# A change to a kernel

A Trainium2 kernel in raw Bass. Each change is traced through the code before it is run; then its result is given, and at the end why.

## The inputs

From the reference program:

~~~python
D_MODEL = 1024
BATCH = 1
SEQ = 1024
DEPTH = 1
CHUNK = 64
LEFT_CHUNKS = 8
BAND = (LEFT_CHUNKS + 1) * CHUNK
ATT_HEADS = 8
ATT_HEAD_DIM = 64
ATT_WIDTH = ATT_HEADS * ATT_HEAD_DIM
MAX_REL_DIST = 128
SGU_CHUNK = 128
SGU_GROUPS = 4
SGU_WIDTH = 512
SGU_GROUP_DIM = SGU_WIDTH // SGU_GROUPS
N_BRANCHES = 2
IN_WIDTH = 3 * ATT_WIDTH + 2 * SGU_WIDTH + N_BRANCHES * D_MODEL
D_FF = -(-(8 * D_MODEL) // (3 * 256)) * 256
EPS = 1e-6
_first_inputs = first_inputs
_narrow_inputs = first_inputs
D_PLE = 256
M_HEADS = 4
M_HEAD_DIM = 128
M_WIDTH = M_HEADS * M_HEAD_DIM
M_CONV = 5
M_CHUNK = 64
N_GATE = 4 * M_HEADS
A_HEADS = 8
A_KV_HEADS = 2
A_HEAD_DIM = 64
A_WIDTH = A_HEADS * A_HEAD_DIM
A_KV_WIDTH = A_KV_HEADS * A_HEAD_DIM
A_GROUP = A_HEADS // A_KV_HEADS
WINDOW = 128
A_BLOCK = 128
MIX_WIDTH = M_WIDTH + A_WIDTH
IN_WIDTH_2 = 4 * M_WIDTH + N_GATE + A_WIDTH + 2 * A_KV_WIDTH
D_FF_2 = ((-(-8 * D_MODEL // 3) + 255) // 256) * 256
ALPHA = (2 * DEPTH) ** 0.25
KW = 16
def setup_inputs(seed=0):
    out = dict(first_inputs(seed))
    for name, value in second_inputs(seed + 1).items():
        if name != "x":
            out[name + "_2"] = value
    for name, value in third_inputs(seed + 2).items():
        if name != "x":
            out[name + "_3"] = value
    return out
def setup_inputs(seed=0):
    import zlib
    import numpy as np
    out = dict(_drawn_inputs(seed))
    spreads = {}
    factors = {'conv_b_2': 35.832}
    for name, (base, spread) in spreads.items():
        noise = np.random.default_rng([zlib.crc32(name.encode()), seed]).standard_normal(out[name].shape)
        drawn = base * np.exp(spread * noise) if base else spread * noise
        out[name] = __import__('jax').numpy.asarray(drawn.astype(out[name].dtype))
    for name, factor in factors.items():
        out[name] = (out[name] * factor).astype(out[name].dtype)
    return out
~~~

## The kernel

This version passes the check below. Parts that the changes do not touch are left out, as marked.

~~~python
from contextlib import ExitStack, contextmanager
import numpy as np
import concourse.bass as bass
from concourse import mybir
F32 = mybir.dt.float32
F32R = mybir.dt.float32r
ALU = mybir.AluOpType
ACT = mybir.ActivationFunctionType
P = 128
TOK = 1024
HALF = 512
D = 1024
KT = D // P
TT = TOK // P
# ... lines 15 to 21 left out
class Turns:
    def __init__(self, engine):
        self.engine, self.base, self.per, self.reg, self.start = engine, {}, {}, None, {}
        self.turn = self.block = 0
    def count(self, name):
        n = self.base.get(name, 0)
        return n if self.reg is None or not self.per.get(name) else self.reg * self.per[name] + n
    def next(self, name):
        self.base[name] = self.base.get(name, 0) + 1
        return self.count(name)
# ... lines 32 to 34 left out
    def loop(self, times, **per):
        first, turn, block = dict(self.base), self.turn, self.block
# ... lines 37 to 45 left out
class Chain:
    def __init__(self, engine, sem):
        self.engine, self.sem, self.n, self.waited = engine, sem, 0, 0
    def link(self, instruction):
        instruction.then_inc(self.sem, 1)
        self.n += 1
        return instruction
    def sync(self):
        if self.n > self.waited:
            self.engine.wait_ge(self.sem, self.n)
            self.waited = self.n
    def reset(self):
        self.sync()
        if self.n:
            self.engine.sem_clear(self.sem)
        self.n = self.waited = 0
PARAMS = [("norm_mix", 8), ("b_gate", 16), ("norm_ffn", 8), ("norm_final", 8),
          ("heads", 52), ("gate_b", 1), ("sink", 8),
          ("ln1_g", 8), ("ln1_b", 8), ("ln2_g", 8), ("ln2_b", 8),
          ("ln3_g", 8), ("glu", 136), ("b_z", 4), ("cln_g", 4), ("cln_b", 4),
          ("pw_b", 4), ("gn_conv", 4), ("pairs", 20), ("final_g", 8),
          ("eps6", 1), ("eps5", 1)]
# ... lines 68 to 75 left out
HEAD_PAR = 2 * (TAPS + 1) + 1
FFN_TILES = 22
FFN_PAIRS = FFN_TILES // 2
# ... lines 79 to 84 stand in the diff
REACH = CONV_TAPS // 2
GLU_PAR = CONV_TAPS + 3
TAPS_BY_GLU = 12
# ... lines 88 to 91 left out
def keys_1(p):
    first = max(0, p - 4)
    return first * P, (p + 1 - first) * P, ATT_BIAS_1 - (p + 1 - first) * P
def keys_2(p):
    first, last = max(0, p - 1), min(TT - 1, p + 1)
    return first * P, (last + 1 - first) * P, (first - p + 1) * P
# ... lines 98 to 101 left out
def mixer_program(nc, x_t, blocks, n_blocks, params, consts, bias_1, bias_2, bias_3, sgu_rows, sgu_w, p_t,
                  out_t):
    with ExitStack() as ctx:
        def at(name, kib, shape, dtype=F32):
            return nc.alloc_sbuf_tensor_at(name, shape, dtype, offset=RESERVED + int(kib * 1024))
        ctx.enter_context(nc.sbuf_tensor("arena", [P, 52 * 1024 - 256], F32))
        raw = at("raw", 0, [P, 2, 1024])
        w_hi = at("w_hi", 8, [P, 2, 8, P], F32R)
        w_lo = at("w_lo", 16, [P, 2, 8, P], F32R)
# ... lines 111 to 115 left out
        ident = at("ident", 202.125, [P, P])
        mean_w = at("mean_w", 202.625, [P, P])
# ... lines 118 to 166 left out
        before = at("before", 193.75, [64, TT])
# ... lines 168 to 180 left out
        local = attention_buffers("local_", 120, 151, 182.25, 3 * P)
        local.q_t = at("local_queries", 124, [P, TOK])
        local.k_t = conv_in[:, 1, 4:TOK + 4]
# ... lines 184 to 192 stand in the diff
            q_t=at("near_q_t", 140.625, [P, TOK]), k_t=at("near_k_t", 144.625, [P, TOK]),
            v_tok=at("near_v_tok", 148.625, [P, TT, P]), v_t=at("near_v_t", 156.625, [P, TOK]),
            scores=at("near_scores", 164.625, [P, 2, 2, 384]), probs=at("near_probs", 152.625, [P, 2, 2, 384]),
# ... lines 196 to 201 left out
        q_bias = at("q_bias", 203.6875, [P, HEAD_PAIRS])
# ... lines 203 to 206 left out
        z_conv = [at(f"z_conv{j}", kib, [P, TOK])[:, :] for j, kib in enumerate((140.625, 144.625, 148.625, 188.625))]
        conv_rstd = at("conv_rstd", 160.625, [P, TOK])
        conv_square = at("conv_square", 164.625, [P, 2, TOK])
        c_hi = [at(f"c_hi{j}", kib, [P, TOK], F32R)[:, :] for j, kib in enumerate((164.625, 168.625, 156.625, 192.625))]
# ... lines 211 to 217 left out
        acc_all = ctx.enter_context(nc.psum_tensor("acc", [P, 4 * TOK], F32))
        acc = [acc_all[:, s * TOK:(s + 1) * TOK] for s in range(2)]
        turned = [acc_all[:, 2 * TOK + b * HALF:2 * TOK + (b + 1) * HALF] for b in range(3)]
        att_out = acc_all[:, 2 * TOK + 3 * HALF:4 * TOK]
        def sem(name):
            return ctx.enter_context(nc.semaphore(name))
        raw_in = [sem("raw_in0"), sem("raw_in1")]
        hi_split, w_split, w_used = sem("hi_split"), sem("w_split"), sem("w_used")
        acc_full = [sem("acc_full0"), sem("acc_full1")]
        acc_free = [sem("acc_free0"), sem("acc_free1")]
        x_in = [sem(f"x_in{k}") for k in range(KT)]
        const_in, x_back, bias_in, sgu_in = sem("const_in"), sem("x_back"), sem("bias_in"), sem("sgu_in")
        mask_in, p_in, group_in, stored = sem("mask_in"), sem("p_in"), sem("group_in"), sem("stored")
        rows_ready, hi_ready, lo_ready = sem("rows_ready"), sem("hi_ready"), sem("lo_ready")
        squared, square_used = sem("squared"), sem("square_used")
        sum_ready, centred = sem("sum_ready"), sem("centred")
        exp_done, p_ready, first_scored = sem("exp_done"), sem("p_ready"), sem("first_scored")
        turned_full, turned_copied, pv_done = sem("turned_full"), sem("turned_copied"), sem("pv_done")
        zero_ready, sgu_w_ready = sem("zero_ready"), sem("sgu_w_ready")
        var_ready, std_ready, ln_ready = sem("var_ready"), sem("std_ready"), sem("ln_ready")
        rows_done, soft_ready, cols_ready = sem("rows_done"), sem("soft_ready"), sem("cols_ready")
        ends_in, cols_made, cols_exp, chunk_full = sem("ends_in"), sem("cols_made"), sem("cols_exp"), sem("chunk_full")
        k_made, v_made, past_full, past_made = sem("k_made"), sem("v_made"), sem("past_full"), sem("past_made")
        q_exp = sem("q_exp")
        head_ready, r_out, r_in = sem("head_ready"), sem("r_out"), sem("r_in")
        conv_summed, conv_ready = sem("conv_summed"), sem("conv_ready")
# ... lines 244 to 249 stand in the diff
            return par[:, COL[name] + k:COL[name] + k + 1]
        block = ctx.enter_context(nc.Block())
        def claim(e, t):
            s = t.turn % 2
            if t.some(f"acc{s}"):
                e.wait_ge(acc_free[s], t.count(f"acc{s}"))
            return s
        def await_acc(e, t):
            s = t.turn % 2
            e.wait_ge(acc_full[s], t.next(f"acc{s}"))
            t.turn += 1
            return s
        def pass_acc(t, turns=1):
            for _ in range(turns):
                t.next(f"acc{t.turn % 2}")
                t.turn += 1
# ... lines 266 to 268 left out
        def take_block(pe, t):
            pe.wait_ge(w_split, t.next("block"))
            t.block += 1
            return (t.block - 1) % 2
# ... lines 273 to 275 left out
        def product(pe, t, pieces, fresh, parts_from=None):
            s = claim(pe, t)
            last = len(pieces) - 1
            for n, (slot, tile, hi, lo) in enumerate(pieces):
                if parts_from is not None:
                    pe.wait_ge(lo_ready, parts_from + n + 1)
                for m, (w, part) in enumerate(((w_hi, hi), (w_hi, lo), (w_lo, hi))):
                    for half in range(2):
                        c = slice(half * HALF, (half + 1) * HALF)
                        ins = pe.matmul(acc[s][:, c], w[:, slot, tile, :], part[:, c],
                                        start=(n == 0 and m == 0), stop=(n == last and m == 2))
                        if fresh and n == 0 and m == 0 and half == 0:
                            ins.then_inc(w_used, 1)
            ins.then_inc(acc_full[s], 1)
            t.next(f"acc{s}")
            t.turn += 1
        def feature_block(pe, t, parts_from=None):
            slot = take_block(pe, t)
            product(pe, t, [(slot, k, x_hi[:, k, :], x_lo[:, k, :]) for k in range(KT)], True, parts_from)
        def block_part(pe, t, slot, s, first, after):
            for k in range(first, after):
                for m, (w, part) in enumerate(((w_hi, x_hi), (w_hi, x_lo), (w_lo, x_hi))):
                    for half in range(2):
# ... lines 299 to 301 left out
                        if k == 0 and m == 0 and half == 0:
                            ins.then_inc(w_used, 1)
            if after == KT:
                ins.then_inc(acc_full[s], 1)
        def feature_pair(pe, t, parts_from):
# ... lines 307 to 311 left out
            def tile_of(b, k):
                for m, (w, part) in enumerate(((w_hi, x_hi), (w_hi, x_lo), (w_lo, x_hi))):
                    for half in range(2):
                        c = slice(half * HALF, (half + 1) * HALF)
                        ins = pe.matmul(acc[accs[b]][:, c], w[:, slots[b], k, :], part[:, k, c],
                                        start=(k == 0 and m == 0), stop=(k == KT - 1 and m == 2))
                        if (b, k, m, half) in ((0, 0, 0, 0), (1, KT - 1 - PAIR_LAG, 0, 0)):
                            ins.then_inc(w_used, 1)
# ... lines 320 to 330 left out
        def skip_block(pe, t):
            slot, s = take_block(pe, t), claim(pe, t)
            pe.matmul(acc[s][:, 0:P], w_hi[:, slot, 0, :], x_hi[:, 0, 0:P], start=True, stop=True).then_inc(w_used, 1)
        def turn_tiles(pe, t, source):
            s = claim(pe, t)
            for i in range(TT):
# ... lines 337 to 348 stand in the diff
                pe.wait_ge(squared, t.next("squared"))
                for half in range(2):
                    c = slice(half * HALF, (half + 1) * HALF)
                    ins = pe.matmul(acc[s][:, c], mean_w[:, :], square[:, k % 2, c],
# ... lines 353 to 358 left out
        def split_hi(act, t, source, hi):
            act.activation(hi, source, ACT.Copy).then_inc(hi_ready, 1)
            t.next("hi_ready")
        def split_lo(dve, t, source, hi, lo):
            dve.wait_ge(hi_ready, t.next("hi_ready"))
            dve.tensor_tensor(lo, source, hi.bitcast(F32), ALU.subtract).then_inc(lo_ready, 1)
            t.next("lo_ready")
        def mean_of_sum(pe, t):
            pe.wait_ge(sum_ready, t.next("sum_ready"))
            s = claim(pe, t)
            for half in range(2):
                c = slice(half * HALF, (half + 1) * HALF)
                ins = pe.matmul(acc[s][:, c], mean_w[:, :], rstd[:, c], start=True, stop=True)
            ins.then_inc(acc_full[s], 1)
            take_turn(pe, t)
# ... lines 374 to 389 stand in the diff
                    t.next("squared")
        def inverse_root(act, ch, out, source, eps, scale=1.0):
            ch.link(act.activation(out, source, ACT.Ln, bias=col(eps), scale=scale))
# ... lines 393 to 398 left out
        def square_to_sum(act, t, k):
            if k == 2 or k >= 4:
                t.next("square_used")
            if k >= 2:
                act.wait_ge(square_used, t.count("square_used"))
            act.activation(square[:, k % 2, :], h[:, k, :], ACT.Square).then_inc(squared, 1)
# ... lines 405 to 413 stand in the diff
                    else:
# ... lines 415 to 420 stand in the diff
                    act.wait_ge(hi_ready, t.count("hi_ready"))
                first = not rows and not t.some("acc0")
                for k in range(KT):
                    if first:
                        act.wait_ge(x_in[k], 16)
                    if rows:
                        s = t.turn % 2
                        pass_acc(t)
                        act.wait_ge(acc_free[s], t.count(f"acc{s}"))
# ... lines 430 to 435 stand in the diff
                if mode == "out":
                    act.dma_start(out_t[k * P:(k + 1) * P, :], out_rows[:, k, :]).then_inc(stored, 16)
                    continue
                if mode == "hold":
                    squares(act, t, k, row, col(beta, k))
                    if k % 2 == 0:
                        act.activation(h[:, k, :], row, ACT.Identity, bias=col(beta, k)).then_inc(hi_ready, 1)
# ... lines 443 to 446 left out
                if beta is not None:
                    ch.link(act.activation(row, row, ACT.Identity, bias=col(beta, k)))
                    ch.sync()
                if mode == "keep":
                    ch.link(act.activation(h[:, k, :], row, ACT.Copy, scale=ALPHA))
                split_hi(act, t, row, x_hi[:, k, :])
                t.next("lo_ready")
            if mode in ("split", "keep"):
                act.wait_ge(lo_ready, t.count("lo_ready"))
        def sum_tiles(dve, t, ch, centre, rows):
            for k in range(KT + 1):
                if rows and k < KT:
                    s = await_acc(dve, t)
# ... lines 460 to 463 left out
                if not centre:
# ... lines 465 to 467 left out
                if centre and rows:
                    done = t.turn - 1 if k == KT else t.turn - 2
                    dve.wait_ge(acc_free[done % 2], t.count(f"acc{done % 2}"))
                if j > 1:
                    ch.sync()
                    if not centre:
                        dve.wait_ge(square_used, t.count("square_used"))
                new = h[:, j, :] if centre else square[:, j % 2, :]
                old = rstd[:, :] if j > 1 else h[:, 0, :] if centre else square[:, 0, :]
# ... lines 477 to 479 left out
                elif centre:
                    ch.link(ins)
# ... lines 482 to 488 stand in the diff
                s = await_acc(dve, t)
                for k in range(KT):
                    t.next("squared")
                    if k < KT - 1:
                        t.next("square_used")
                    ins = dve.tensor_tensor(h[:, k, :], h[:, k, :], acc[s], ALU.subtract)
# ... lines 495 to 500 stand in the diff
                    if k >= 2 and k % 2 == 0 and mode == "hold":
                        dve.wait_ge(hi_ready, t.next("hi_ready"))
                    if k >= 3 and k % 2 and mode == "hold":
                        ch.sync()
                    if k >= 2 and mode in ("split", "keep"):
                        dve.wait_ge(lo_ready, t.count("lo_ready"))
                    row = out_rows[:, k, :] if mode == "out" else normed[:, k % 2, :]
                    dve.scalar_tensor_tensor(out=row, in0=h[:, k, :], scalar=col(gain, k), in1=rstd[:, :],
                                             op0=ALU.mult, op1=ALU.mult).then_inc(rows_ready, 1)
                if k >= 1 and mode == "hold":
                    made = t.next("squared")
                    if k < KT:
                        t.next("square_used")
# ... lines 514 to 519 stand in the diff
                dve.wait_ge(hi_ready, t.next("hi_ready"))
                ch.sync()
        def expect_parts(t, n):
# ... lines 523 to 526 left out
            return before
        def await_parts(pe, t, n):
            for _ in range(n):
# ... lines 530 to 536 stand in the diff
            def score(p):
                first, count, _ = keys(p)
                if joint:
                    s = claim(pe, t)
                    take_turn(pe, t)
                    for side in range(2):
                        ins = pe.matmul(acc[s][:, side * HALF:side * HALF + count],
                                        a.q_t[rows_of(side), p * P:(p + 1) * P],
                                        a.k_t[rows_of(side), first:first + count], start=True, stop=True)
# ... lines 546 to 548 left out
                for _ in range(2):
                    slots.append(claim(pe, t))
                    take_turn(pe, t)
                for c0 in range(0, count, 512):
                    c1 = min(count, c0 + 512)
                    for side in range(2):
                        ins = pe.matmul(acc[slots[side]][:, c0:c1], a.q_t[rows_of(side), p * P:(p + 1) * P],
                                        a.k_t[rows_of(side), first + c0:first + c1], start=True, stop=True)
                        if c1 == count:
                            ins.then_inc(acc_full[slots[side]], 1)
            def turn_probs(p):
                count = keys(p)[1]
# ... lines 561 to 571 left out
                if count > HALF:
# ... lines 573 to 575 left out
            def weigh_values(p):
                first, count, _ = keys(p)
                tiles = -(-count // P)
                if p == TT - 1:
                    for _ in range(3 if count > HALF else 2):
                        pe.wait_ge(turned_copied, t.next("turned_copied"))
                for c in range(tiles):
                    w = min(P, count - c * P)
                    for side in range(2):
                        ins = pe.matmul(att_out[rows_of(side), p % 4 * P:(p % 4 + 1) * P],
                                        a.v_tok[0:w, first // P + c, rows_of(side)],
# ... lines 587 to 591 left out
            for n in range(TT + 2):
                if n + ahead < TT:
                    score(n + ahead)
                if n == TT and next_block:
# ... lines 596 to 601 stand in the diff
                    if n == TT + 1 and next_block:
                        block_part(pe, t, slot, s, 3, 4)
                    weigh_values(n - 2)
            if next_block:
                block_part(pe, t, slot, s, 4, KT)
        def joint_vector(dve, t, ch, a, keys, limits, sink):
            def take_scores(p):
                _, count, bias_at = keys(p)
                own, s = 8 * (p % 2), await_acc(dve, t)
                for side in range(2):
                    ins = dve.tensor_tensor_reduce(
                        out=a.scores[:, p % 2, side, sink:sink + count],
                        in0=acc[s][:, side * HALF:side * HALF + count],
# ... lines 615 to 618 left out
            def norm_probs(p):
                count, own = keys(p)[1], 8 * (p % 2)
# ... lines 621 to 633 left out
        def att_vector(dve, t, ch, a, keys):
            def take_scores(p):
                _, count, bias_at = keys(p)
                slots = [await_acc(dve, t) for _ in range(2)]
# ... lines 638 to 660 left out
        def att_scalar(act, t, ch, a, keys, joint=False, sink=0, bias=None, by_columns=False):
# ... lines 662 to 717 left out
        def add_row(dve, t, j):
            s = await_acc(dve, t)
            dve.tensor_tensor(h[:, j, :], h[:, j, :], acc[s], ALU.add).then_inc(acc_free[s], 1)
        def add_rows(dve, t, ch):
            for j in range(KT):
                add_row(dve, t, j)
# ... lines 724 to 727 left out
        def qkv_scalar(act, t, a):
            for dst, scale in ((a.v_t[:, :], 1.0), (a.q_t[:, :], 0.125),
                               (a.v_tok[:, :, :].rearrange("p a b -> p (a b)"), 1.0), (a.k_t[:, :], 1.0)):
                s = await_acc(act, t)
                act.activation(dst, acc[s], ACT.Copy, scale=scale).then_inc(acc_free[s], 1)
# ... lines 733 to 764 left out
        def sgu_tensor(pe, t):
# ... lines 766 to 787 left out
            await_parts(pe, t, SGU_TILES)
# ... lines 789 to 793 left out
        def take_gate(act, t, branch):
            s = await_acc(act, t)
            act.activation(gate[:, branch, :], acc[s], ACT.Sigmoid, bias=small[:, 56 + branch:57 + branch])\
               .then_inc(acc_free[s], 1)
        def sgu_scalar(act, t, ch):
            act.wait_ge(lo_ready, t.count("lo_ready"))
            act.dma_start(sgu_par[:, :, :], sgu_rows.rearrange("r n -> (r n)").partition_broadcast(P)).then_inc(sgu_in, 16)
            for pair in range(2):
                for q in range(2):
                    s = await_acc(act, t)
                    act.activation(vs_t[:, q, :], acc[s], ACT.Gelu_apprx_tanh).then_inc(acc_free[s], 1)
                for j in (2 * pair, 2 * pair + 1):
                    s = await_acc(act, t)
# ... lines 807 to 811 left out
            for j in range(SGU_TILES):
                s = await_acc(act, t)
# ... lines 814 to 826 left out
        def sgu_vector(dve, t, ch):
# ... lines 828 to 849 left out
            for g in range(SGU_TILES):
                if g == 2:
                    pass_acc(t)
                s = await_acc(dve, t)
# ... lines 854 to 866 left out
        def merge_branches_tensor(pe, t):
            slot = take_block(pe, t)
            product(pe, t, [(slot, k, att_hi[:, k, :], att_lo[:, k, :]) for k in range(4)], True)
            product(pe, t, [(slot, 4 + k, sgu_hi[:, k, :], sgu_lo[:, k, :]) for k in range(4)], False)
        def merge_rows_tensor(pe, t):
            await_parts(pe, t, 1)
# ... lines 873 to 898 left out
        def merge_branches_vector(dve, t, ch):
            for branch in range(2):
                s = await_acc(dve, t)
# ... lines 902 to 913 left out
        def ffn_tensor(pe, t):
# ... lines 915 to 917 left out
            with t.loop(FFN_PAIRS - 1, acc0=6, acc1=6, block=6, hi_ready=2, lo_ready=2):
                feature_block(pe, t)
                await_parts(pe, t, 2)
# ... lines 921 to 924 left out
            await_parts(pe, t, 2)
            row_block(pe, t, [(hid_hi[:, k, :], hid_lo[:, k, :]) for k in range(2)])
        def hidden_scalar(act, t, rows):
            for k in range(2):
                s = await_acc(act, t)
# ... lines 930 to 943 left out
        def hidden_vector(dve, t, ch, rows):
            for k in range(2):
# ... lines 946 to 951 left out
                s = await_acc(dve, t)
# ... lines 953 to 973 left out
        def conv_input(act, t, part):
            s = await_acc(act, t)
            act.activation(conv_in[:, part, 4:TOK + 4], acc[s], ACT.Copy).then_inc(acc_free[s], 1)
        def take_value(act, t):
            s = await_acc(act, t)
            act.activation(vm_t[:, :], acc[s], ACT.Copy).then_inc(acc_free[s], 1)
        def gates_scalar(act, t, ch):
            act.dma_start(masks[:, :, :], consts[:, 2 * P:4 * P].rearrange("p (a b) -> p a b", b=P)).then_inc(mask_in, 16)
            s = await_acc(act, t)
# ... lines 983 to 995 left out
            s = await_acc(act, t)
# ... lines 997 to 1088 left out
        def mix_rows(pe, t):
            await_parts(pe, t, 1)
# ... lines 1091 to 1097 left out
        def head_tensor(pe, t, head):
# ... lines 1099 to 1155 left out
            slot, s = take_block(pe, t), claim(pe, t)
            take_turn(pe, t)
            parts = (0, 0, 2, 4, KT) if head else (0, 4, 6, 7, KT)
# ... lines 1159 to 1168 left out
        def head_scalar(act, t, ch, head):
            def conv_silu(head, part):
                if part == 0:
                    act.wait_ge(head_ready, head + 1)
                act.wait_ge(conv_summed, 2 * head + part + 1)
# ... lines 1174 to 1176 left out
            def output_gate():
                s = await_acc(act, t)
# ... lines 1179 to 1183 left out
            def take_values():
                act.wait_ge(chunk_full, 2 * head + 2)
                act.activation(v_one[:, :, 0:P], NUM[0].rearrange("p (a b) -> p a b", b=P), ACT.Copy).then_inc(v_made, 1)
# ... lines 1187 to 1232 left out
        def head_vector(dve, t, ch, head, taken):
# ... lines 1234 to 1251 left out
            for way in range(2):
                rows = chunks(w_own[:, way, :])
# ... lines 1254 to 1256 left out
            for way in range(2):
                rows = chunks(w_own[:, way, :])
# ... lines 1259 to 1281 left out
            s = await_acc(dve, t)
# ... lines 1283 to 1347 left out
        def window_tensor(pe, t):
            turn_tiles(pe, t, conv_in[:, 0, 4:TOK + 4])
            feature_block(pe, t)
            mix_rows(pe, t)
            for n in range(HEAD_PAIRS):
                if n:
                    await_parts(pe, t, 1)
# ... lines 1355 to 1364 stand in the diff
        def window_scalar(act, t, ch):
            split_mix(act, t)
            s = await_acc(act, t)
            act.activation(local.v_tok[:, :, :].rearrange("p a b -> p (a b)"), acc[s], ACT.Copy).then_inc(acc_free[s], 1)
            for n in range(HEAD_PAIRS):
# ... lines 1370 to 1378 stand in the diff
            ch.link(dve.tensor_scalar(small[:, 40:48], par[:, COL["sink"]:COL["sink"] + 8], -1.0, None, ALU.mult))
            ch.sync()
# ... lines 1381 to 1387 stand in the diff
                ch.sync()
                joint_vector(dve, t, ch, local, keys_2, [small[:, 40 + 2 * n + side:41 + 2 * n + side] for side in range(2)],
# ... lines 1390 to 1411 stand in the diff
                    if not first:
                        act.wait_ge(ple_used, t.next("ple_used"))
                    s = await_acc(act, t)
                    act.activation(ple_gate[:, q, :], acc[s], ACT.Sigmoid).then_inc(acc_free[s], 1)
            gates(True)
# ... lines 1417 to 1427 stand in the diff
                pass_acc(t)
                dve.wait_ge(acc_free[s], t.count(f"acc{s}"))
                ch.link(dve.tensor_tensor(ple_gate[:, n % 2, :], ple_gate[:, n % 2, :], ple[:, n, :], ALU.mult))
# ... lines 1431 to 1440 left out
        STAT = [acc_all[:, 2 * TOK:3 * TOK], acc_all[:, 3 * TOK:4 * TOK]]
# ... lines 1442 to 1446 left out
        def glu_scalar(act, t, ch):
            act.dma_start(group_w[:, :], consts[:, 4 * P:5 * P]).then_inc(group_in, 16)
            for j in range(CONV_TILES):
                if j >= 2:
                    act.wait_ge(acc_free[(t.turn + 1) % 2], t.count(f"acc{(t.turn + 1) % 2}"))
                s = await_acc(act, t)
# ... lines 1453 to 1470 left out
        def glu_vector(dve, t, ch):
# ... lines 1472 to 1475 left out
            for j in range(CONV_TILES):
# ... lines 1477 to 1479 left out
                s = await_acc(dve, t)
# ... lines 1481 to 1496 left out
        def near_rows(pe, t):
            await_parts(pe, t, 1)
# ... lines 1499 to 1512 left out
        def conv_tensor(pe, t):
# ... lines 1514 to 1522 left out
            slot, s = take_block(pe, t), claim(pe, t)
# ... lines 1524 to 1538 left out
            await_parts(pe, t, CONV_TILES)
            for b in range(CONV_TILES // 2):
                slot = take_block(pe, t)
# ... lines 1542 to 1548 left out
            await_parts(pe, t, CONV_TILES)
            row_block(pe, t, [(g_hi[:, k, :], g_lo[:, k, :]) for k in range(CONV_TILES)])
        def near_scalar(act, t, ch):
            def take(dst, func, scale=1.0, bias=0.0):
                s = await_acc(act, t)
                act.activation(dst, acc[s], func, scale=scale, bias=bias).then_inc(acc_free[s], 1)
            def take_by_columns(dst, func, scale=1.0, bias=0.0):
                s = await_acc(act, t)
# ... lines 1557 to 1587 left out
        def conv_scalar(act, t, ch):
            def take_z(j):
                s = await_acc(act, t)
                act.activation(z_conv[j], acc[s], ACT.Silu, bias=col("b_z", j)).then_inc(acc_free[s], 1)
            def take_y(g):
                s = await_acc(act, t)
# ... lines 1594 to 1596 left out
            def take_log(use, bank, out, eps="eps6", scale=1.0):
                act.wait_ge(stat_full, use + 1)
                act.activation(out, STAT[bank], ACT.Ln, bias=col(eps), scale=scale).then_inc(stat_free, 1)
# ... lines 1600 to 1669 left out
        def conv_vector(dve, t, ch):
# ... lines 1671 to 1695 left out
            def part(g):
# ... lines 1697 to 1713 left out
        def _(sp):
            sp.dma_start(raw[:, 0, :], blocks[0]).then_inc(raw_in[0], 16)
            sp.dma_start(raw[:, 1, :], blocks[1]).then_inc(raw_in[1], 16)
            with sp.Fori(1, n_blocks // 2) as i:
                for slot in range(2):
                    sp.wait_ge(w_split, 2 * i - 1 + slot)
                    sp.dma_start(raw[:, slot, :], blocks[bass.ds(2 * i + slot, 1)].rearrange("a p n -> p (a n)"))\
                      .then_inc(raw_in[slot], 16)
        @block.gpsimd
        def _(pool):
# ... lines 1724 to 1729 left out
            def split_block(slot):
                whole = raw[:, slot, :]
                hi = w_hi[:, slot, :, :].rearrange("p a b -> p (a b)")
                pool.tensor_tensor(hi, whole, nothing, ALU.add).then_inc(hi_split, 1)
                return whole, hi, w_lo[:, slot, :, :].rearrange("p a b -> p (a b)")
            for b in range(2):
                pool.wait_ge(raw_in[b], 16)
                whole, hi, lo = split_block(b)
                pool.wait_ge(hi_split, b + 1)
                pool.tensor_tensor(lo, whole, hi.bitcast(F32), ALU.subtract).then_inc(w_split, 1)
            with pool.Fori(1, n_blocks // 2) as i:
                for slot in range(2):
                    pool.wait_ge(w_used, 2 * i + slot)
                    pool.wait_ge(raw_in[slot], 16 * i + 16)
                    whole, hi, lo = split_block(slot)
                    pool.wait_ge(hi_split, 2 * i + slot + 1)
                    pool.tensor_tensor(lo, whole, hi.bitcast(F32), ALU.subtract).then_inc(w_split, 1)
        @block.tensor
        def _(pe):
# ... lines 1749 to 1751 left out
            norm_tensor(pe, t, (34, 30))
            att1_tensor(pe, t)
            sgu_tensor(pe, t)
            merge_tensor(pe, t)
            norm_tensor(pe, t, (20, 30))
            ffn_tensor(pe, t)
# ... lines 1758 to 1765 stand in the diff
            norm_tensor(pe, t, (26, 30), held=True)
            glu_tensor(pe, t)
            near_tensor(pe, t)
            conv_tensor(pe, t)
            norm_tensor(pe, t, (14, 0))
        @block.scalar
        def _(act):
            t, ch = Turns(act), Chain(act, s_chain)
            act.dma_start(par[:, :], params).then_inc(const_in, 16)
            act.dma_start(ident[:, :], consts[:, 0:P]).then_inc(const_in, 16)
            act.dma_start(mean_w[:, :], consts[:, P:2 * P]).then_inc(const_in, 16)
# ... lines 1777 to 1780 left out
            norm_scalar(act, t, ch, "split")
# ... lines 1782 to 1784 left out
            norm_scalar(act, t, ch, "split", rows=True)
            ffn_scalar(act, t, ch)
            norm_scalar(act, t, ch, "keep", rows=True)
# ... lines 1788 to 1794 stand in the diff
            norm_scalar(act, t, ch, "hold", centre=True, eps="eps5", beta="ln2_b")
            norm_scalar(act, t, ch, "split", summed=True)
            glu_scalar(act, t, ch)
            near_scalar(act, t, ch)
            conv_scalar(act, t, ch)
            norm_scalar(act, t, ch, "out", rows=True)
            act.wait_ge(stored, 16 * KT)
        @block.vector
        def _(dve):
            t, ch = Turns(dve), Chain(dve, v_chain)
            dve.wait_ge(const_in, 48)
            norm_vector(dve, t, ch, "split", "norm_mix")
# ... lines 1807 to 1809 left out
            norm_vector(dve, t, ch, "split", "norm_ffn", rows=True)
            ffn_vector(dve, t, ch)
            norm_vector(dve, t, ch, "keep", "norm_final", rows=True)
# ... lines 1813 to 1819 stand in the diff
            norm_vector(dve, t, ch, "hold", "ln2_g", centre=True, summed=True, beta="ln2_b")
            norm_vector(dve, t, ch, "split", "ln3_g", summed=True)
            glu_vector(dve, t, ch)
            near_vector(dve, t, ch)
            conv_vector(dve, t, ch)
            norm_vector(dve, t, ch, "out", "final_g", rows=True)
# ... lines 1826 to 1829 left out
def row_blocks(w, k, n=1):
    parts = w[k * P:(k + n) * P].reshape(n, P, KT, P).transpose(1, 2, 0, 3)
    return [parts[:, g * (KT // n):(g + 1) * (KT // n)].reshape(P, KT, P) for g in range(n)]
def ffn_blocks(w_in, w_out):
    hidden = w_in.shape[1] // 2 // P
    for i in range(hidden // 2 + 1):
        columns = [c for k in (2 * i, 2 * i + 1) if k < hidden for c in (k, hidden + k)]
        rows = row_blocks(w_out, 2 * i - 2, 2) if i else []
        yield from [column_block(w_in, c) for c in columns[:1]] + rows + [column_block(w_in, c) for c in columns[1:]]
def first_blocks(w_in, w_br_att, w_br_sgu, w_out, w_ffn_in, w_ffn_out):
    for hp in range(HEAD_PAIRS):
        for group in (2, 0, 1):
            yield column_block(w_in, 4 * group + hp)
# ... lines 1843 to 1845 left out
    for n in range(KT + 1):
        if n < KT:
            yield column_block(w_in, 20 + n)
            yield column_block(w_in, 28 + n)
        if n:
            yield from row_blocks(w_out, n - 1)
        if n < KT:
            both = np.concatenate([w_br_att, w_br_sgu])[:, n * P:(n + 1) * P]
            yield both.reshape(KT, P, P).transpose(1, 0, 2)
    yield from ffn_blocks(w_ffn_in, w_ffn_out)
# ... lines 1856 to 1860 left out
def second_blocks(w_in, w_out, w_ffn_in, w_ffn_out, w_ple_gate, w_ple_proj):
    gates, a_q, a_k = 2048, 2064, 2576
    yield column_block(spread_gates(w_in[:, gates:a_q]), 0)
    yield column_block(w_in, 0)
    yield column_block(w_in, 4)
    for head in range(M_HEADS):
        yield column_block(w_in, 8 + head)
        if head:
            yield from row_blocks(w_out, head - 1)
        following = [column_block(w_in, head + 1), column_block(w_in, 4 + head + 1)] if head < M_HEADS - 1 \
            else [column_block(w_in[:, a_k:], 1), column_block(w_in[:, a_k:], 0)]
        out_gate = column_block(w_in, 12 + head)
# ... lines 1873 to 1887 stand in the diff
    for j in range(CONV_TILES):
        yield column_block(w_in, 4 + j)
        yield column_block(w_in, j)
    yield column_block(w_in, 20)
    for pair in range(HEAD_PAIRS):
        for group in (12, 16, 24):
            yield column_block(w_in, group + pair)
        if pair:
            yield from row_blocks(w_out, 4 + pair - 1)
        yield column_block(w_in, 21 + pair if pair < HEAD_PAIRS - 1 else 8)
    for j in range(1, CONV_TILES):
        yield column_block(w_in, 8 + j)
    for b in range(2):
        yield pw_w[:, 2 * b * P:(2 * b + 2) * P].reshape(4, P, 2, P).transpose(1, 2, 0, 3).reshape(P, KT, P)
    yield from row_blocks(w_out, 4 + HEAD_PAIRS - 1)
    yield from row_blocks(w_out, 0, 4)
def near_bias(rpb):
    table = np.full((HEADS, P, N_BIAS_3), NEG, np.float32)
    for p in (0, 1, TT - 1):
        first, count, at = BIAS_3[p]
        q, k = p * P + np.arange(P)[:, None], first + np.arange(count)[None, :]
# ... lines 1909 to 1992 left out
~~~

## The check

Each version is built for the chip and then run in the instruction-level simulator with its race detector on. The run must end, and the outputs must be finite and agree with the reference within bounds. A version can fail by a data race, a semaphore race, a deadlock, NaN or inf, wrong values, a read of memory that it has not written, or a refusal by the build. The simulator fills memory that was never written with NaN and refuses most reads of bytes that still belong to an earlier tile. The race detector takes semaphore waits and drains, with what follows from them, as order. Queue order serves between TensorE's matmuls and transposes, except in the row-tile case below; on another engine it does not order a compute instruction's write after an earlier compute instruction's read, whatever the distance. It also counts as data races, when nothing orders them, two engines on one PSUM bank and 32-partition quadrant, reads included; two matmuls from different row tiles of one tiling mode into one bank and quadrant; and two Pool instructions in which different Q7 cores both read or both write the same 16 partitions, the cores being counted from each operand's start partition. A wait on an engine's compute instruction covers its earlier compute instructions. Most reads of SBUF or PSUM bytes last written under another tensor's name are refused, padding included.

## Change 1, to the kernel above

~~~diff
--- before.py
+++ after.py
@@ -79,6 +79,7 @@
 ATT_BIAS_1 = 640
 HEADS = 8
 HEAD_PAIRS = HEADS // 2
+PLE_PARTS = 2 * KT
 SGU_TILES = 4
 CONV_TILES = 4
 CONV_TAPS = 31
@@ -184,9 +185,9 @@
         local.scores = at("window_scores", 190, [P, 2, 2, 392])
         att2_hi = at("att2_hi", 161, [P, TOK], F32R)
         att2_lo = at("att2_lo", 165, [P, TOK], F32R)
-        p_rows = at("p_rows", 120, [P, 2, TOK])
-        p_hi = at("p_hi", 176, [P, 2, TOK], F32R)
-        p_lo = at("p_lo", 184, [P, 2, TOK], F32R)
+        p_hi = at("p_hi", 72, [P, 2, TOK], F32R)
+        p_rows = at("p_rows", 80, [P, 2, TOK])
+        p_lo = at("p_lo", 80, [P, 2, TOK], F32R)
         ple = at("ple", 144, [P, KT, TOK])
         ple_gate = at("ple_gate", 120, [P, 2, TOK])
         near = Buffers(
@@ -244,6 +245,7 @@
         args_ready, w_exp = sem("args_ready"), sem("w_exp")
         num_full, num_free, h_ready = sem("num_full"), sem("num_free"), sem("h_ready")
         ple_used, conv_done = sem("ple_used"), sem("conv_done")
+        ple_full, ple_taken, ple_moved = sem("ple_full"), sem("ple_taken"), sem("ple_moved")
         stat_full, stat_free = sem("stat_full"), sem("stat_free")
         v_chain, s_chain = sem("v_chain"), sem("s_chain")
         def col(name, k=0):
@@ -337,12 +339,13 @@
                 ins = pe.transpose(acc[s][:, i * P:(i + 1) * P], source[:, i * P:(i + 1) * P], ident[:, :])
             ins.then_inc(acc_full[s], 1)
             take_turn(pe, t)
-        def row_block(pe, t, operands):
+        def row_block(pe, t, operands, release=True):
             n = len(operands)
             for _ in range(n):
                 slot = take_block(pe, t)
                 for j in range(KT // n):
-                    product(pe, t, [(slot, j * n + k, hi, lo) for k, (hi, lo) in enumerate(operands)], j == 0)
+                    product(pe, t, [(slot, j * n + k, hi, lo) for k, (hi, lo) in enumerate(operands)],
+                            release and j == 0)
         def sum_squares(pe, t, tiles=KT, weights=None):
             s = claim(pe, t)
             for k in range(tiles):
@@ -374,16 +377,65 @@
         def keep_clock(pe, n):
             for _ in range(n):
                 pe.matmul(acc_all[:, 2 * TOK:2 * TOK + P], mean_w[:, :], ident[:, :], start=True, stop=True)
-        def norm_tensor(pe, t, idle, centre=False, held=False):
+        def release_blocks(pe, t, n):
+            s = claim(pe, t)
+            pe.matmul(acc[s][:, 0:P], mean_w[:, :], ident[:, :], start=True, stop=True).then_inc(w_used, n)
+        ple_banks = [acc_all[:, (4 + b) * HALF:(5 + b) * HALF] for b in (2, 0, 1, 3)]
+        def ple_parts(pe, slot, first, after):
+            for i in range(first, after):
+                if 4 <= i < 12:
+                    pe.wait_ge(ple_taken, i - 3)
+                elif 12 <= i < 15:
+                    pe.wait_ge(ple_moved, i - 11)
+                elif i == 15:
+                    pe.wait_ge(ple_taken, 9)
+                c = slice(i % 2 * HALF, (i % 2 + 1) * HALF)
+                for k in range(2):
+                    for m, (w, part) in enumerate(((w_hi, p_hi), (w_hi, p_lo), (w_lo, p_hi))):
+                        ins = pe.matmul(ple_banks[i % 4], w[:, slot, i // 2 % 4 * 2 + k, :], part[:, k, c],
+                                        start=(k == 0 and m == 0), stop=(k == 1 and m == 2))
+                ins.then_inc(ple_full, 1)
+        def ple_beside_norm(pe, t, slot):
+            def parts(stage):
+                if stage == 0:
+                    ple_parts(pe, slot, 3, 6)
+                elif stage == 1:
+                    ple_parts(pe, slot, 6, 8)
+                    release_blocks(pe, t, 2)
+                else:
+                    ple_parts(pe, take_block(pe, t), 8, 16)
+            return parts
+        def take_ple(act, first, after):
+            for i in range(first, after):
+                act.wait_ge(ple_full, i + 1)
+                act.activation(ple[:, i // 2, i % 2 * HALF:(i % 2 + 1) * HALF], ple_banks[i % 4], ACT.Copy)\
+                   .then_inc(ple_taken, 1)
+        def take_ple_beside_norm(act):
+            def parts(stage):
+                first, after = ((3, 6), (6, 8), (11, 12))[stage]
+                take_ple(act, first, after)
+            return parts
+        def move_ple(dve):
+            for i in range(8, 11):
+                dve.wait_ge(ple_full, i + 1)
+                dve.tensor_copy(ple[:, i // 2, i % 2 * HALF:(i % 2 + 1) * HALF], ple_banks[i % 4])\
+                   .then_inc(ple_moved, 1)
+        def norm_tensor(pe, t, idle, centre=False, held=False, beside=None):
+            if beside is not None:
+                beside(0)
             keep_clock(pe, idle[0])
             if held:
                 sum_squares(pe, t)
                 keep_clock(pe, idle[1])
                 return
             mean_of_sum(pe, t)
+            if beside is not None:
+                beside(1)
             keep_clock(pe, idle[1])
             if centre:
                 sum_squares(pe, t)
+                if beside is not None:
+                    beside(2)
                 keep_clock(pe, idle[2])
             else:
                 for _ in range(KT):
@@ -405,9 +457,11 @@
             if k == KT - 1:
                 t.next("square_used")
         def norm_scalar(act, t, ch, mode, centre=False, rows=False, eps="eps6", beta=None,
-                        summed=False):
+                        summed=False, beside=None):
             if centre:
                 pass_acc(t, KT + 1 if rows else 1)
+                if beside is not None:
+                    beside(0)
                 for k in range(KT):
                     if k < KT - 1:
                         act.wait_ge(centred, t.next("centred"))
@@ -415,6 +469,8 @@
                         act.wait_ge(acc_free[(t.turn - 1) % 2], t.count(f"acc{(t.turn - 1) % 2}"))
                     squares(act, t, k, h[:, k, :])
                 t.next("square_used")
+                if beside is not None:
+                    beside(1)
             elif not summed:
                 if not rows and t.some("acc0"):
                     await_all_taken(act, t)
@@ -430,6 +486,8 @@
                     square_to_sum(act, t, k)
             s = await_acc(act, t)
             inverse_root(act, ch, rstd[:, :], acc[s], eps).then_inc(acc_free[s], 1)
+            if beside is not None:
+                beside(2)
             for k in range(KT):
                 row = normed[:, k % 2, :]
                 act.wait_ge(rows_ready, t.next("rows_ready"))
@@ -482,7 +540,7 @@
                 else:
                     ins.then_inc(square_used, 1)
                     t.next("square_used")
-        def norm_vector(dve, t, ch, mode, gain, centre=False, rows=False, summed=False, beta=None):
+        def norm_vector(dve, t, ch, mode, gain, centre=False, rows=False, summed=False, beta=None, beside=None):
             if not summed:
                 sum_tiles(dve, t, ch, centre, rows)
             if centre:
@@ -495,6 +553,8 @@
                     ins.then_inc(centred if k < KT - 1 else acc_free[s], 1)
             s = t.turn % 2
             pass_acc(t)
+            if beside is not None:
+                beside()
             dve.wait_ge(acc_free[s], t.count(f"acc{s}"))
             for k in range(KT + 1):
                 if k < KT:
@@ -514,6 +574,8 @@
                     if k % 2 == 0:
                         dve.wait_ge(squared, made)
                         ch.link(dve.tensor_scalar(h[:, k - 1, :], normed[:, 1, :], col(beta, k - 1), None, ALU.add))
+                if beside is not None and k - 1 == KT // 2:
+                    dve.wait_ge(ple_full, PLE_PARTS)
                 if k >= 1 and mode in ("split", "keep"):
                     split_lo(dve, t, normed[:, (k - 1) % 2, :], x_hi[:, k - 1, :], x_lo[:, k - 1, :])
             if mode == "hold":
@@ -530,7 +592,7 @@
                 t.next("hi_ready")
                 t.next("lo_ready")
             pe.wait_ge(lo_ready, t.count("lo_ready"))
-        def att_tensor(pe, t, a, keys, next_block=True, joint=False, sink=0):
+        def att_tensor(pe, t, a, keys, next_block=True, joint=False, sink=0, beside=None):
             ahead = 1 if joint else 0
             def rows_of(side):
                 return slice(64 * side, 64 * side + 64)
@@ -596,6 +658,8 @@
                     slot, s = take_block(pe, t), claim(pe, t)
                     take_turn(pe, t)
                     block_part(pe, t, slot, s, 0, 3)
+                if n == TT and beside is not None:
+                    beside()
                 if 1 <= n <= TT:
                     turn_probs(n - 1)
                 if n >= 2:
@@ -1355,10 +1419,17 @@
                     row_block(pe, t, [(att2_hi[:, :], att2_lo[:, :])])
                 else:
                     await_all_taken(pe, t)
-                att_tensor(pe, t, local, keys_2, next_block=n < HEAD_PAIRS - 1, joint=True, sink=1)
-            keep_clock(pe, 12)
+                if n < HEAD_PAIRS - 1:
+                    att_tensor(pe, t, local, keys_2, joint=True, sink=1)
+            release_blocks(pe, t, 1)
+            await_parts(pe, t, 2)
+            slot = take_block(pe, t)
+            att_tensor(pe, t, local, keys_2, next_block=False, joint=True, sink=1,
+                       beside=lambda: ple_parts(pe, slot, 0, 1))
+            ple_parts(pe, slot, 1, 3)
             await_parts(pe, t, 1)
-            row_block(pe, t, [(att2_hi[:, :], att2_lo[:, :])])
+            row_block(pe, t, [(att2_hi[:, :], att2_lo[:, :])], release=False)
+            return slot
         def take_total(act, t, ch, a, hi):
             split_hi(act, t, a.total[:, :], hi)
             t.next("lo_ready")
@@ -1370,9 +1441,17 @@
                 act.dma_start(local.bias[:, :, 0:3 * P], bias_2[n]).then_inc(bias_in, 16)
                 s = await_acc(act, t)
                 act.activation(local.q_t[:, :], acc[s], ACT.Copy, scale=0.125).then_inc(acc_free[s], 1)
+                if n == HEAD_PAIRS - 1:
+                    act.dma_start(p_rows[:, :, :], p_t.rearrange("(k p) n -> p k n", p=P)).then_inc(p_in, 16)
+                    act.wait_ge(p_in, 16)
+                    for k in range(2):
+                        split_hi(act, t, p_rows[:, k, :], p_hi[:, k, :])
+                        t.next("lo_ready")
                 pass_acc(t, KT)
                 att_scalar(act, t, ch, local, keys_2, joint=True, sink=1)
                 take_total(act, t, ch, local, att2_hi[:, :])
+            act.wait_ge(lo_ready, t.count("lo_ready"))
+            take_ple(act, 0, 3)
         def window_vector(dve, t, ch):
             pass_acc(t, 2)
             add_rows(dve, t, ch)
@@ -1381,7 +1460,11 @@
             for n in range(HEAD_PAIRS):
                 if n:
                     pass_acc(t)
-                    add_rows(dve, t, ch)
+                    for j in range(KT):
+                        add_row(dve, t, j)
+                        if n == HEAD_PAIRS - 1 and j == 3:
+                            for k in range(2):
+                                split_lo(dve, t, p_rows[:, k, :], p_hi[:, k, :], p_lo[:, k, :])
                 dve.wait_ge(bias_in, t.next("bias_in") * 16)
                 ch.link(dve.tensor_copy(local.scores[:, :, :, 0],
                                         small[:, 40 + 2 * n:42 + 2 * n].unsqueeze(1).to_broadcast([P, 2, 2])))
@@ -1390,22 +1473,10 @@
                              1)
                 split_lo(dve, t, local.total[:, :], att2_hi[:, :], att2_lo[:, :])
         def ple_tensor(pe, t):
-            keep_clock(pe, 14)
-            await_parts(pe, t, 2)
-            row_block(pe, t, [(p_hi[:, k, :], p_lo[:, k, :]) for k in range(2)])
             with t.loop(KT // 2, acc0=1, acc1=1, block=2):
                 feature_block(pe, t)
                 feature_block(pe, t)
         def ple_scalar(act, t, ch):
-            act.wait_ge(lo_ready, t.count("lo_ready"))
-            act.dma_start(p_rows[:, :, :], p_t.rearrange("(k p) n -> p k n", p=P)).then_inc(p_in, 16)
-            act.wait_ge(p_in, 16)
-            for k in range(2):
-                split_hi(act, t, p_rows[:, k, :], p_hi[:, k, :])
-                t.next("lo_ready")
-            for n in range(KT):
-                s = await_acc(act, t)
-                act.activation(ple[:, n, :], acc[s], ACT.Copy).then_inc(acc_free[s], 1)
             act.wait_ge(lo_ready, t.count("lo_ready"))
             def gates(first):
                 for q in range(2):
@@ -1417,11 +1488,8 @@
             with t.loop(KT // 2 - 1, acc0=1, acc1=1, ple_used=2):
                 gates(False)
         def ple_vector(dve, t, ch):
-            for k in range(2):
-                split_lo(dve, t, p_rows[:, k, :], p_hi[:, k, :], p_lo[:, k, :])
-            pass_acc(t, KT)
-            for s in range(2):
-                dve.wait_ge(acc_free[s], t.count(f"acc{s}"))
+            dve.wait_ge(ple_taken, PLE_PARTS - 3)
+            dve.wait_ge(ple_moved, 3)
             ch.reset()
             for n in range(KT):
                 s = t.turn % 2
@@ -1758,8 +1826,8 @@
             norm_tensor(pe, t, (16, 34))
             gates_tensor(pe, t)
             mlstm_tensor(pe, t)
-            window_tensor(pe, t)
-            norm_tensor(pe, t, (20, 9, 38), centre=True)
+            slot = window_tensor(pe, t)
+            norm_tensor(pe, t, (0, 0, 0), centre=True, beside=ple_beside_norm(pe, t, slot))
             ffn_tensor(pe, t)
             ple_tensor(pe, t)
             norm_tensor(pe, t, (20, 9, 0), centre=True)
@@ -1788,7 +1856,9 @@
             gates_scalar(act, t, ch)
             mlstm_scalar(act, t, ch)
             window_scalar(act, t, ch)
-            norm_scalar(act, t, ch, "keep", centre=True, rows=True, eps="eps5", beta="ln1_b")
+            norm_scalar(act, t, ch, "keep", centre=True, rows=True, eps="eps5", beta="ln1_b",
+                        beside=take_ple_beside_norm(act))
+            take_ple(act, 12, 16)
             ffn_scalar(act, t, ch)
             pass_acc(t, KT)
             ple_scalar(act, t, ch)
@@ -1813,7 +1883,7 @@
             gates_vector(dve, t, ch)
             mlstm_vector(dve, t, ch)
             window_vector(dve, t, ch)
-            norm_vector(dve, t, ch, "keep", "ln1_g", centre=True, rows=True)
+            norm_vector(dve, t, ch, "keep", "ln1_g", centre=True, rows=True, beside=lambda: move_ple(dve))
             ffn_vector(dve, t, ch)
             add_rows(dve, t, ch)
             ple_vector(dve, t, ch)
@@ -1873,15 +1943,18 @@
         yield from (following[0], out_gate, following[1]) if head else (out_gate, *following)
     q_heads = w_in[:, a_q:a_k].reshape(D, 2, 4, 64)
     out_heads = w_out[512:].reshape(2, 4, 64, D)
+    ple_blocks = row_blocks(w_ple_proj, 0, 2)
     for n in range(HEAD_PAIRS + 1):
         if n < HEAD_PAIRS:
             yield column_block(q_heads[:, :, n].reshape(D, P), 0)
         if n == 0:
             yield from row_blocks(w_out, M_HEADS - 1)
+        if n == HEAD_PAIRS:
+            yield ple_blocks[0]
         if n:
             yield from row_blocks(out_heads[:, n - 1].reshape(P, D), 0)
+    yield ple_blocks[1]
     yield from ffn_blocks(w_ffn_in, w_ffn_out)
-    yield from row_blocks(w_ple_proj, 0, 2)
     for n in range(KT):
         yield column_block(w_ple_gate, n)
 def third_blocks(w_in, pw_w, w_out):
~~~

### Trace

1. Hunks in order:
 - `PLE_PARTS` = 16.
 - `p_hi` moves to 72–80 KiB; `p_rows` and `p_lo` share 80–88.
 - Semaphores `ple_full`, `ple_taken`, `ple_moved` are added.
 - `row_block` gains `release`.
 - New helpers: `release_blocks`, and over PSUM banks 4–7 `ple_parts` and the takers/movers.
 - The norms gain `beside`; `norm_vector` waits `ple_full` at k-1 == 4.
 - `att_tensor` gains `beside`.
 - `window_*` load and split `p_rows` at n = 3, and start the projection.
 - `ple_*` lose the projection.
 - Idle counts become (0, 0, 0).
 - `second_blocks` moves both ple blocks.

2. Weight order. Let q3 be block b and the row block of pair 2 be b+1. The generator at n = 4 yields `ple_blocks[0]` (b+2), the row block of pair 3 (b+3), then `ple_blocks[1]` (b+4), then ffn (b+5). PE takes b+2 before the last `att_tensor`, b+3 in `row_block`, b+4 in stage 2. The orders agree. FFN shifts by two blocks, so slot parity in its loops holds, and the ple-gate loop keeps its former index.

3. Can a slot be refilled early? Pool waits `w_used` ≥ m for block m, which overwrites m-2. q3 and b+1 bring it to b+2. `release_blocks(pe, t, 1)` follows all of b+1's matmuls and makes b+3, so block b+3 may overwrite b+1. `release=False` adds nothing for b+3. `release_blocks(pe, t, 2)` follows parts 6 and 7, the last of `ple_blocks[0]`, and makes b+5: b+4 over the finished b+2, b+5 over the finished b+3. FFN's first matmul makes b+6, after all of b+4. Neither early reuse nor a starved wait appears. Matmuls complete in program order by the Trainium skill's TensorE page, which carries this.

4. Does `release_blocks` spoil an accumulator? It calls `claim` without taking a turn, so the target's reader has finished. The next claimant has the same s and begins with `start=True`. In the window that is a score of side 0, whose row tile also starts at row 0. In the norm it is `sum_squares`. Its operands are `mean_w` and `ident`, not `x_hi`.

5. Tile index. A ple block is [j, k] with k fastest, four j per block. `i // 2 % 4 * 2 + k` gives i=0: tiles 0,1; i=7: 6,7; i=8: 0,1; i=15: 6,7. The destination is `ple[:, i // 2, half]`. The three hi/lo products all appear, start and stop bracketing six matmuls in one bank.

6. Banks: i%4 = 0,1,2,3 maps to 6,4,5,7. Part 0 is issued at n == TT before `turn_probs(7)`. Joint counts are at most 384, and `3 if count > HALF else 2` shows two turned banks in that form, so bank 6 is spare; the copy lines themselves are left out. Parts 1 and 2 (banks 4, 5) follow `weigh_values(7)`, which waits `turned_copied` twice. Part 3 (bank 7, `att_out`) follows `await_parts(pe, t, 1)`, which needs the split of `total`, later than the reads of `att_out`.

7. Reuse of banks. Part 4 waits taken ≥ 1, part 8 ≥ 5, part 11 ≥ 8. ACT takes 0–2, 3–5, 6–7 in order, so these counts name parts 0, 4 and 7. Parts 12, 13, 14 wait moved 1, 2, 3 (parts 8, 9, 10). Part 15 waits taken ≥ 9, which is part 11. Each reader waits `ple_full` ≥ i+1. No two engines meet in a bank. The final total is 3+3+2+1+4 = 13 taken, matching `PLE_PARTS - 3`.

8. Deadlock in the norm? PE: 3–5, mean, 6–7, release, squares, 8–15. ACT: 3–5, squares, 6–7, log/exp, 11, rows, 12–15. DVE: centring, move 8–10, rows. PE's part 6 needs taken 3, served by ACT stage 0 before any square. Part 11 needs taken 8, served after the squares. Part 12 needs DVE's moves, which need only parts 8–10. Part 15 needs ACT's 11, taken before the rows. DVE's wait for `ple_full` 16 comes after its moves, and ACT's take of 11 waits on no row. ACT's late takes gate no PE part. No cycle exists.

9. Counters. hi_ready/lo_ready at n = 3: ACT splits p twice, then `total`. DVE adds rows 0–3, does two `split_lo`, then rows 4–7, then `total`. PE awaits 2, then 1. All three agree. Eight accumulator turns disappear from PE, ACT and DVE alike. DVE's two splits wait only on ACT, which needs q3's `acc_full`, already issued by PE.

10. In-place bytes: `p_rows` and `p_lo` coincide. For each k, DVE waits for ACT's `hi_ready`, then reads `p_rows[:, k]` and writes the same addresses as `p_lo[:, k]`. It is one elementwise instruction at equal offsets with two SBUF inputs; the skill's VectorE page excludes 2-port modes for `tensor_tensor`, so the split-half overlap hazard does not arise. k=1 touches other bytes. Later reads use the name `p_lo`.

11. What lives at 72–88? The allocation lines are left out. DVE's guard sits directly before `split_lo` of tile 4, consistent with `x_lo` spanning 56–88, tiles 4–7 being the p buffers. The load needs old `x_lo` readers finished: ACT first waits `acc_full` of q3, whose last matmul comes after the last `x_lo` read before the norm. DVE rewrites tiles 4–7 only after `ple_full` ≥ 16, hence after every p read, and all before FFN reads them.

12. `ple` at 144–176 now lives through the norm and FFN. Early writes: parts 0–2 fill 144–150, after ACT's wait on `lo_ready`. That wait covers DVE, and through `hi_ready` ACT's own earlier reads. Part 3 onward follows PE's last row block, so `att2_hi`/`att2_lo` (161–169) are read by then. Whether FFN or norm scratch lies in 144–176 is in lines left out; nothing printed places it there.

13. Removed waits. `ple_vector` lost the `acc_free` waits; `ple_taken` 13 and `ple_moved` 3 replace them, DVE's own writes included. `ple_gate` is still written after ACT's `lo_ready` wait. The last norm's `keep_clock` on bank 4 follows gate products whose claims depend on ACT gates, later than take 13.

14. Weighing: weights, banks, counters and moved buffers all close on printed lines. The riskiest access is DVE's rewrite of `x_lo[:, 4]` over `p_hi`, closed by `dve.wait_ge(ple_full, PLE_PARTS)`. The remaining doubt is the unseen placement of norm and FFN scratch against `ple`. The forecast is a pass.

Verdict before the run: it passes the check (chance of passing: 77 in 100).

### Result

The version passed the check. It also gave the right result on a Trainium2 chip.

## Why change 1 passed

A near version failed with a data race:

~~~text
PsumBankConflict: PSUM bank conflict (core 0): Activation READ(acc) and the earlier PE WRITE(acc) both use PSUM bank 4, partitions 0-31, and nothing orders them: the earlier instruction is PE instruction #8812 and engine Activation is only synchronized with PE instructions through #8810.
Prior Instruction I-5523 :  PE Matmult out=[dt.float32@acc_set+2048:[[4096, 128], [1, 128]]] in=[dt.float32@ident_57_set:[[128, 128], [1, 128]], dt.float32@mean_w_58_set:[[128, 128], [1, 128]]] start_tensor_calc=True stop_tensor_calc=True tile_size=(128, 128) tile_position=(0, 0) 
[cut]
~~~

From that version to this one:

~~~diff
--- before.py
+++ after.py
@@ -378,6 +378,7 @@
             for _ in range(n):
                 pe.matmul(acc_all[:, 2 * TOK:2 * TOK + P], mean_w[:, :], ident[:, :], start=True, stop=True)
-        def release_blocks(pe, n):
-            pe.matmul(acc_all[:, 2 * TOK:2 * TOK + P], mean_w[:, :], ident[:, :], start=True, stop=True).then_inc(w_used, n)
+        def release_blocks(pe, t, n):
+            s = claim(pe, t)
+            pe.matmul(acc[s][:, 0:P], mean_w[:, :], ident[:, :], start=True, stop=True).then_inc(w_used, n)
         ple_banks = [acc_all[:, (4 + b) * HALF:(5 + b) * HALF] for b in (2, 0, 1, 3)]
         def ple_parts(pe, slot, first, after):
@@ -401,5 +402,5 @@
                 elif stage == 1:
                     ple_parts(pe, slot, 6, 8)
-                    release_blocks(pe, 2)
+                    release_blocks(pe, t, 2)
                 else:
                     ple_parts(pe, take_block(pe, t), 8, 16)
@@ -1421,5 +1422,5 @@
                 if n < HEAD_PAIRS - 1:
                     att_tensor(pe, t, local, keys_2, joint=True, sink=1)
-            release_blocks(pe, 1)
+            release_blocks(pe, t, 1)
             await_parts(pe, t, 2)
             slot = take_block(pe, t)
@@ -1827,5 +1828,5 @@
             mlstm_tensor(pe, t)
             slot = window_tensor(pe, t)
-            norm_tensor(pe, t, (2, 0, 0), centre=True, beside=ple_beside_norm(pe, t, slot))
+            norm_tensor(pe, t, (0, 0, 0), centre=True, beside=ple_beside_norm(pe, t, slot))
             ffn_tensor(pe, t)
             ple_tensor(pe, t)
~~~

The tightest place is PSUM bank 4. `ple_banks` puts parts 1, 5, 9 and 13 there, and `keep_clock` also writes there, at `acc_all[:, 2 * TOK:2 * TOK + P]` (float column 2048, bank 4). In stage 0 PE issues parts 3 to 5, part 5 in bank 4. ACT reads it once `ple_full` reaches 6, and no `ple_taken` wait of PE covers that read until part 9, which waits for `ple_taken` 6.

Two lines keep later writes out. The first is `norm_tensor(pe, t, (0, 0, 0), ...)`, so no clock matmul follows in that norm. The second is `release_blocks`, which now claims an accumulator, `acc[s][:, 0:P]`, in the first four banks; its `claim` waits for that accumulator's last reader.

The near version used `(2, 0, 0)` and a release in bank 4. The message names an ACT read of `acc` in bank 4 and a matmul of `mean_w` and `ident` to column 2048, #8812, with ACT synchronized only through #8810. The two-instruction gap likely means the second clock matmul right after part 5. The old release after part 7 stands open too: parts 6 and 7 wait for `ple_taken` 3 and 4 only, not 6 (not run alone).

The message gives the rule, one bank and quadrant with nothing ordering two engines; the Trainium skill's PSUM page makes two engines on one bank and quadrant at once a hardware error.

The trace in hindsight. The forecast was right. One clause of step 8 is false: the `ple_taken` 3 that part 6 needs is served by `take_ple(act, 0, 3)` in `window_scalar`, while ACT stage 0 takes parts 3 to 5 and so first serves part 7, which needs 4; its finding of no cycle stands. Step 4 decided half of the matter: the release lands in an accumulator whose reader has finished. Step 7 recounts correctly (3+3+2+1+4 = 13 takes, waits matched to parts 0 to 7, 8 to 10 and 11). Its "No two engines meet in a bank" is true, but was tested only for the parts; no step asked what the first clock matmuls of this norm would do to bank 4, and step 1 merely listed the zero counts. Steps 6, 11 and 12 rested on left-out lines (turned banks, `x_lo` at 56–88, FFN scratch against `ple`); the simulator's pass settles those doubts for the check, and the reported chip run gave the right result.

To carry over. When a change gives idle PSUM banks a real use, check every throwaway matmul that still writes them, such as clock keepers and semaphore releases, against each engine's pending reads of that bank.
